# A change to a kernel

A Trainium2 kernel in raw Bass. Each change is traced through the code before it is run; then its result is given, and at the end why.

## The inputs

From the reference program:

~~~python
D_MODEL = 1024
BATCH = 1
SEQ = 256
DEPTH = 2
EPS = 1e-6
ROPE_THETA = 10000.0
D_FF = 2816
GDN_HEADS = 4
GDN_DK = 128
GDN_DV = 128
GDN_CONV = 4
GDN_CHUNK = 64
RET_HEADS = 4
RET_DK = 64
RET_DV = 128
RET_CHUNK = 64
DIL_HEADS = 4
DIL_DH = 128
DIL_PATTERNS = ((128, 1), (512, 4), (2048, 16))
DIFF_HEADS = 4
DIFF_DK = 64
DIFF_DV = 128
Q_BLOCK = 128
GDN_QK_W = GDN_HEADS * GDN_DK
GDN_V_W = GDN_HEADS * GDN_DV
GDN_CONV_W = 2 * GDN_QK_W + GDN_V_W
RET_QK_W = RET_HEADS * RET_DK
RET_V_W = RET_HEADS * RET_DV
IN0_SPLITS = (GDN_CONV_W, GDN_V_W, GDN_HEADS, GDN_HEADS, RET_QK_W, RET_QK_W, RET_V_W, RET_V_W)
IN0_W = sum(IN0_SPLITS)
MIX0_W = GDN_V_W + RET_V_W
DIL_W = DIL_HEADS * DIL_DH
DIFF_QK_W = DIFF_HEADS * 2 * DIFF_DK
DIFF_V_W = DIFF_HEADS * DIFF_DV
IN1_SPLITS = (DIL_W, DIL_W, DIL_W, DIFF_QK_W, DIFF_QK_W, DIFF_V_W)
IN1_W = sum(IN1_SPLITS)
MIX1_W = DIL_W + DIFF_V_W
MEM_LEN = 256
GROUP_WIDTH = D_MODEL // 2
D_MIX = 3 * GROUP_WIDTH
MOBA_HEAD_DIM = 64
def setup_inputs(seed=0):
    out = dict(first_inputs(seed))
    for name, value in second_inputs(seed + 1).items():
        if name != "x":
            out[name + "_2"] = value
    return out
def setup_inputs(seed=0):
    import zlib
    import numpy as np
    out = dict(_drawn_inputs(seed))
    spreads = {}
    factors = {'l0_ffn1_norm': 3.757,
     'l0_gdn_norm': 5.034,
     'l0_ffn2_norm': 6.21,
     'l1_ffn1_norm': 6.699,
     'l1_mix_norm': 3.939,
     'l1_lambda_q1': 5.287,
     'l1_lambda_k1': 7.792,
     'l1_lambda_q2': 4.146,
     'l1_lambda_k2': 7.163,
     'l1_diff_norm': 6.354,
     'l1_ffn2_norm': 8.0,
     'norm_g_2': 4.076,
     'moba_q_norm_2': 8.0,
     'moba_k_norm_2': 8.0,
     'hgrn_lb_logits_2': 3.26,
     'hgrn_o_norm_2': 6.318,
     'mem_norm_g_2': 8.0,
     'mem_q_norm_2': 8.0,
     'mem_k_norm_2': 8.0}
    for name, (base, spread) in spreads.items():
        noise = np.random.default_rng([zlib.crc32(name.encode()), seed]).standard_normal(out[name].shape)
        drawn = base * np.exp(spread * noise) if base else spread * noise
        out[name] = jnp.asarray(drawn.astype(out[name].dtype))
    for name, factor in factors.items():
        out[name] = (out[name] * factor).astype(out[name].dtype)
    return out
~~~

## The kernel

This version passes the check below. Parts that the changes do not touch are left out, as marked.

~~~python
import math
from contextlib import ExitStack
import numpy as np
import concourse.bass as bass
from concourse import mybir
F32 = mybir.dt.float32
F32R = mybir.dt.float32r
I32 = mybir.dt.int32
U32 = mybir.dt.uint32
ALU = mybir.AluOpType
ACT = mybir.ActivationFunctionType
AX = mybir.AxisListType.X
P = 128
SEQ = 256
TILES = SEQ // P
D = 1024
DC = D // P
D_FF = 2816
UPW = 256
UPS = D_FF // UPW
PANEL = DC * UPW
QUARTER = PANEL // 4
SLOTS = 3
# ... lines 24 to 29 left out
COUNTS = [("ffn0", 3 * UPS), ("in0", 14), ("out0", 4), ("ffn1", 3 * UPS), ("ffn2", 3 * UPS),
          ("in1", 12), ("out1", 4), ("ffn3", 3 * UPS), ("mem0", 4), ("in2_0", 20), ("out2_0", 6),
          ("mem1", 4), ("in2_1", 20), ("out2_1", 6)]
BASE = {}
PANELS = 0
for _name, _n in COUNTS:
    BASE[_name] = PANELS
# ... lines 37 to 53 left out
def tables():
    i = np.arange(P)
    part, free = i[:, None], i[None, :]
# ... lines 57 to 122 left out
LATE = {name: (BASE[name] + N_OF[name] + SLOTS - 1, min(BASE[name] + N_OF[name] + SLOTS, PANELS)) for name in DOWNS}
UNCOUNTED = {"out_part", "half", "half_hi", "half_lo", "gate_first", "up_first", "first_hi", "first_lo", "ffn_down", "logs", "split_hi", "split_lo", "ffn", "panel", "load", "store"}
PAIRS = DC // 2
FIRST_SLOT = {"mem0": 0, "pre0": 8, "mem1": 4, "pre1": 0}
# ... lines 127 to 129 left out
def lagged(steps, units):
    return sum(rounds(steps, units), [])
def merge(*chains):
    return [sum((c[i] for c in chains if i < len(c)), []) for i in range(max(map(len, chains)))]
def weave(chain, pieces, places):
    out, rest = [], []
    pieces = sorted(zip(places, range(len(pieces)), pieces))
    for i, r in enumerate(chain):
        out += r + rest
        rest = []
        while pieces and pieces[0][0] <= i:
            out += rest
            first, *rest = pieces.pop(0)[2]
            out.append(first)
# ... lines 144 to 150 stand in the diff
        late = [half_split(s, 1) for s in rest if s[1] in HALVED]
    out[-1] += late
    return out
HALVED = {"split_hi": "half_hi", "split_lo": "half_lo"}
def half_split(step, part):
    e, kind, (n,) = step
    return e, HALVED[kind], (n, part)
NORM_COLS = [("pe", "cn_sum", 1), ("act", "cn_sq", 0), ("act", "cn_rstd", 1), ("dve", "cn_use", 1)]
ATTEND = [("pe", "turn_p", 2), ("pe", "scores", 0), ("pe", "attend", 3), ("act", "p_cols", 2), ("dve", "divide", 1),
# ... lines 160 to 163 left out
NORM_ROPE = NORM_COLS + [("pe", "swap", 2), ("dve", "rope", 2)]
BESIDE_0 = [0, 0, 1, 2, 2, 4, 5, 6, 7, 8, 9, 11, 13, 15, 17, 19]
BESIDE_1 = [0, 0, 1, 1, 2, 3, 4, 5]
# ... lines 167 to 172 stand in the diff
        out += [("act", "split_hi", (n,)), ("dve", "split_lo", (n,))]
    return out
def square_sums(tag):
# ... lines 176 to 179 left out
    before = RESIDUALS.get(tag)
# ... lines 181 to 188 left out
def mem_turns(a):
    return [("pe", "turn_x", ("mem0", b)) for b in (a, a + 1)] + columns("mem0", a) + columns("mem0", a + 1)
def norm_steps(tag):
    before = RESIDUALS.get(tag, "")
# ... lines 193 to 195 left out
def panel_steps(name, extra=None, start=0, stop=None):
    return sum(panel_list(name, extra, start, stop), [])
def panel_list(name, extra=None, start=0, stop=None):
    all_ = []
    for k in range(start, N_OF[name] if stop is None else stop):
        out = []
# ... lines 202 to 208 stand in the diff
            out += splits(n + SLOTS)[:1 if n + SLOTS == late[0] - 1 else 2]
        out += (extra or {}).get(k, [])
    return all_
def ffn_tail(f, tag):
    b = BASE[f"ffn{f}"]
    out = []
    for p in range(FFN_LOOP, len(FFN_PARTS)):
# ... lines 216 to 218 left out
        if p < len(FFN_PARTS) - 2:
            out += splits(b + p + SLOTS)
        elif p == len(FFN_PARTS) - 2:
            out.append(("act", "split_hi", (b + p + SLOTS,)))
        if FFN_PARTS[p][0] == "both":
            out += norm_pairs(tag, (0,))
        if FFN_PARTS[p] == ("late", 4):
# ... lines 226 to 228 left out
        if FFN_PARTS[p] == ("late", 1) and f == 3:
# ... lines 230 to 255 left out
def delta_tail():
# ... lines 257 to 261 left out
    act = [("y", 2, 0), ("t_again", 2, 0), ("y", 2, 1), ("t_again", 2, 1), ("evacuate", "in0", 13), ("half_hi", o + 1, 0), ("half_hi", o + 1, 1), ("cn_sq", ("ro", 0)), ("v_new", 0),
           ("cn_rstd", ("ro", 0)), ("state_copy",), ("half_hi", o + 2, 0), ("cn_sq", ("ro", 1)), ("v_new", 1), ("cn_rstd", ("ro", 1)),
           ("half_hi", o + 2, 1), ("cn_sq", ("do", 0)), ("cn_sq", ("do", 1)), ("cn_rstd", ("do", 0)), ("cn_rstd", ("do", 1)),
# ... lines 265 to 281 left out
                     ("pe", "level", r - 2), ("dve", "level_in", r - 2)] if 0 <= v < 8])
    return out + [[("pe", "hgrn_out", (l, g)) for g in (0, 1)]], ahead
def paired_heads(l):
    out = [[] for _ in range(16)]
    pair = lambda p, *steps: [(e, k, ((f"moba{l}", h),)) for e, k in steps for h in (2 * p, 2 * p + 1)]
    norm = lambda kind, *groups: [("pe" if kind == "cn_sum" else "dve" if kind == "cn_use" else "act", kind, ((f"sq{l}", g),)) for g in groups]
    out[0] += pair(0, ("pe", "scores")) + [("act", "evacuate", (f"in2_{l}", 19))] + norm("cn_sq", 0, 1) + norm("cn_sum", 0, 1)
    for p in range(4):
        a, b, c = 2 * p, 2 * p + 1, 2 * p + 2
        out[a] += pair(p, ("dve", "mask_max"), ("act", "exp"))
        if p in (0, 1):
            out[a] += norm("cn_rstd", p)
        if p in (1, 2):
            out[a] += norm("cn_use", p - 1)
        out[b] += pair(p + 1, ("pe", "scores")) if p < 3 else [("pe", "scores", ((f"matt{l}", h),)) for h in (0, 1)]
        out[b] += pair(p, ("pe", "turn_p"), ("dve", "divide"), ("act", "p_cols"))
        out[c] += pair(p, ("pe", "attend"))
    single = lambda h, *steps: [(e, k, ((f"matt{l}", h),)) for e, k in steps if 0 <= h < 4]
    for r in range(4 + 2):
        out[8 + r] += single(r, ("dve", "mask_max"), ("act", "exp")) + single(r - 1, ("dve", "divide"))
        out[8 + r] += (single(r + 1, ("pe", "scores")) if r else []) + single(r - 1, ("pe", "turn_p"), ("act", "p_cols")) + single(r - 2, ("pe", "attend"))
    return out
def last_mixer(l):
# ... lines 305 to 317 left out
        chains += [[[]] * (h + 1) + [[load]]]
    if l:
        chains += [[[]] * (h + 7) + sum(([[("pe", "turn_back", (b,)), ("act", "rows_back", (b,))], []] for b in range(PAIRS)), [])]
    places = [n + r for r in BESIDE_2]
# ... lines 322 to 328 stand in the diff
def late_splits(name):
    n = BASE[name] + N_OF[name]
    return splits(n + 1, n + 2)
def y_splits(l, b):
# ... lines 333 to 337 left out
def mem_norm(l):
    tag = f"mem{l}"
    return [("pool", "load", (tag,))] + row_stats(tag, 0) + row_stats(tag, 1) + \
        [("dve", "scale", (tag, t)) for t in (0, 1)] + [("pe", "turn_x", (tag, b)) for b in range(PAIRS)]
def all_columns(tag):
    return sum((columns(tag, b) for b in range(PAIRS)), [])
def scaled(tag):
    return sum(([("dve", "norm_x", (tag, b))] + columns(tag, b) for b in range(PAIRS)), [])
def order():
# ... lines 347 to 383 left out
    ropes = [[(e, k, (("r128", g),)) for g in pair for e, k, _ in ROPE] for pair in ((0, 2), (1, 3))]
    heads = rounds(SCORES_FIRST, [("dif", h) for h in range(4)] + [("dil", h) for h in range(4)])
    pair = lambda *steps: [(e, k, (("fo", g),)) for e, k in steps for g in (0, 1)]
    norms = [pair(("act", "cn_sq")), pair(("pe", "cn_sum"), ("act", "cn_rstd"), ("dve", "cn_use"))]
# ... lines 388 to 392 left out
    first, *others = panel_list("mem0")
    out += norm_steps("final") + first
    out += [("pe", "norm_sum", ("final",)), ("act", "rstd", ("final",)), others[0][0]]
    out += [(e, k, a) for b in range(PAIRS) for e, k, a in
            (("dve", "final_x", (2 * b,)), ("dve", "final_x", (2 * b + 1,)), ("act", "sq", ("pre0", b)))] + square_sums("pre0")
    out += others[0][1:]
    for l in range(2):
        if l:
            out += [("pe", "norm_sum", ("pre1",)), ("act", "rstd", ("pre1",))] + others[0]
# ... lines 402 to 409 stand in the diff
            beside[1] = beside[1] + [("dve", "angle", ())]
            beside[3] = [("act", "sines", ())]
        out += panel_steps(f"in2_{l}", beside, 0, 4) + [("act", "logs", ())] + last_mixer(l)
        if l == 0:
            turns = [("pe", "turn_x", ("mem1", b)) for b in range(PAIRS)]
            out += panel_steps("out2_0", {1: [("dve", "scale", ("mem1", t)) for t in (0, 1)]}, 0, 4) + turns + all_columns("mem1") + panel_steps("out2_0", None, 4)
            first, *others = panel_list("mem1")
            out += [(e, k, a) for b in range(PAIRS) for e, k, a in (("dve", "residual", ("out2_0", b)), ("act", "sq", ("pre1", b)))]
            out += square_sums("pre1") + late_splits_of("out2_0") + first
# ... lines 419 to 432 left out
def at(engine, kind, *args):
    return COUNT_AT[engine, kind, args]
def build(nc, x_in, mem_in, pos_in, panels, gains, small_in, tab0, tab1, tab2, tab3, out):
    with ExitStack() as ctx:
        def sb(name, shape, dt=F32):
            return ctx.enter_context(nc.sbuf_tensor(name, shape, dt))
        def sem(name):
            return ctx.enter_context(nc.semaphore(name))
        raw = sb("raw", [P, SLOTS, PANEL])
# ... lines 442 to 445 left out
        act_hi, act_lo = act_two[:, :, 0], act_two[:, :, 1]
        g_two = sb("g_two", [P, 4, 2, SEQ], F32R)
        pair = sb("pair", [P, 2048])
# ... lines 449 to 459 left out
        ps = ctx.enter_context(nc.psum_tensor("ps", [P, 8, 512], F32))
# ... lines 461 to 547 left out
        r_c, ab_s = stat[:, 102:104], stat[:, 104:120]
        zero4 = stat[:, 97:98]
        lbd, lbn, lbl = stat[:, 4:12], stat[:, 12:20], stat[:, 20:28]
        done = {e: sem(f"{e}_done") for e in ("pe", "act", "dve", "pool")}
        pe_done, act_done, dve_done, pool_done = (done[e] for e in ("pe", "act", "dve", "pool"))
        act_chain, dve_chain = sem("act_chain"), sem("dve_chain")
        panel_loaded = [sem(f"panel_loaded_{i}") for i in range(SLOTS)]
        panel_hi, panel_lo, panel_used = sem("panel_hi"), sem("panel_lo"), sem("panel_used")
        gate_added, gate_scaled = sem("gate_added"), sem("gate_scaled")
        silu_done, silu_scaled, up_added = sem("silu_done"), sem("silu_scaled"), sem("up_added")
        gate_read, gate_hi, gate_ready = sem("gate_read"), sem("gate_hi"), sem("gate_ready")
        first_hi, first_lo = sem("first_hi"), sem("first_lo")
        upper_hi = sem("upper_hi")
        upper_order = [a[0] for e, k, a in ORDER if (e, k) == ("act", "half_hi") and a[1] == 0]
        x_loaded = [sem(f"x_loaded_{b}") for b in range(PAIRS)]
        first_loaded = [[sem(f"first_loaded_{n}_{b}") for b in range(PAIRS - 1)] + [panel_loaded[n]] for n in (0, 1)]
        loads = ["gains", "const"] + [a[0] for e, k, a in ORDER if k == "load"]
# ... lines 565 to 570 stand in the diff
        for g in range(2):
            ropes["r64", g] = (rqk[:, 2 * g:2 * g + 2], tab(1, "swap64"), tab(1, "cos64"), tab(1, "sin64"), 3 - g, evac("in0", 11))
        for g in range(4):
            ropes["r128", g] = (cqk[:, 2 * g:2 * g + 2], tab(2, "swap128"), tab(2, "cos128"), tab(2, "sin128"), 6 + g // 2,
                                evac("in1", 4 + g))
            ropes["r64b", g] = (dqk[:, 2 * g:2 * g + 2], tab(2, "swap64"), tab(2, "cos64"), tab(2, "sin64"), 6 + g // 2,
                                evac("in1", g))
# ... lines 578 to 581 left out
        rope_index = {a[0]: i for i, a in enumerate(rope_list)}
        def bank_of(name, k):
            return 4 + (BASE[name] + k) % 2
# ... lines 585 to 622 left out
        att_list = [a[0] for e, k, a in ORDER if k == "scores"]
        att_index = {u: i for i, u in enumerate(att_list)}
# ... lines 625 to 630 left out
        def score_bank(unit, m, back=False):
# ... lines 632 to 634 left out
                return 1 if two(unit) or (i and two(att_list[i - 1])) else 2
            return m if two(unit) else i % 2
        def spans(full):
            return [(0, 256), (256, 512)] if full else [(0, 128), (128, 384)]
# ... lines 639 to 645 stand in the diff
            dest["in0", 8 + k] = (blocks(rg, k), "cols", ACT.Copy)
            dest["in0", 10 + k] = (blocks(rqk, k), "cols", ACT.Copy)
            dest["in0", 12 + k] = (rows(rv, k), "rows", ACT.Copy)
            dest["in1", 8 + k] = (rows(dv, k), "rows", ACT.Copy)
            dest["in1", 10 + k] = (rows(cv, k), "rows", ACT.Copy)
            for l in range(2):
                dest[f"in2_{l}", k] = (blocks(fh, k), "cols", ACT.Copy)
                dest[f"in2_{l}", 2 + k] = (blocks(qh, k), "cols", ACT.Silu)
                dest[f"in2_{l}", 4 + k] = (rows(ih, k), "rows", ACT.Copy)
                dest[f"in2_{l}", 16 + k] = (blocks(qm, k), "cols", ACT.Copy)
                dest[f"in2_{l}", 18 + k] = (rows(mo_v, k), "rows", ACT.Copy)
                dest[f"mem{l}", k] = (blocks(km, k), "cols", ACT.Copy)
                dest[f"mem{l}", 2 + k] = (rows(vm, k), "rows", ACT.Copy)
# ... lines 659 to 665 left out
                dest[f"in2_{l}", 10 + k] = (blocks(z2, k), "cols", ACT.Copy)
        def sum_bank(tag):
            return 0 if tag in ("ffn0", "ffn3") else 7
        def part_of(n):
# ... lines 670 to 676 stand in the diff
            a = 8 + 2 * i if i < 2 else 4
            return act_two[:, a:a + 2] if i in (0, 1, UPS - 1) else g_two[:, 2 * (i % 2):2 * (i % 2) + 2]
        def blocks_again(k):
            return g_two[:, 0:4] if k == 2 else act_two[:, 8:12]
        def g_of(i):
            return g_kept[:, i - 2] if 2 <= i < 8 else pair[:, 1024:1536]
# ... lines 683 to 688 left out
        def slot_of(tag, c):
            return (c + 4) % DC if tag == "ffn1" else (FIRST_SLOT.get(tag, 0) + c) % 12
        def turned(tag, b):
            if tag == "mem0":
                return ps[:, b]
            return ps[:, (0 if tag == "ffn0" else 4) + b]
        def rows_of(tag):
            return mem0_rows if tag == "mem0" else xn_rows
# ... lines 697 to 726 left out
        def out_block(l, b):
            first = (FIRST_SLOT[f"pre{l}"] + (b if b < 4 else b - 4)) % 12
# ... lines 729 to 737 left out
        def load_quarter(engine, n, b):
            c = slice(QUARTER * b, QUARTER * b + QUARTER)
            engine.dma_start(raw[:, n, c], panels[n][:, c]).then_inc(first_loaded[n][b], 16)
        @block.sync
        def _(sp):
            sp.dma_start(const[:], tab0).then_inc(loaded["const"], 16)
            sp.dma_start(gain_rows, gains).then_inc(loaded["gains"], 16)
            for b in range(PAIRS):
                c = slice(SEQ * b, SEQ * b + SEQ)
                sp.dma_start(xn_rows[:, :, c], x_in[:, :, c]).then_inc(x_loaded[b], 16)
                load_quarter(sp, 0, b)
            for b in range(PAIRS):
                load_quarter(sp, 1, b)
            def load_panel(n):
                if n >= SLOTS:
                    sp.wait_ge(panel_lo, n - SLOTS + 1)
                s, (kind, i, b) = n % SLOTS, part_of(n)
                if kind in ("early", "late"):
                    a = 0 if kind == "early" else D // 2
                    for m in range(2):
# ... lines 758 to 763 stand in the diff
                        source = b + (n - b + 2) % 4
                    if b in (BASE["in2_0"], BASE["in2_1"]) and n - b < 4:
                        source = b + (n - b + 2) % 4
                    sp.dma_start(raw[:, s], panels[source]).then_inc(panel_loaded[s], 16)
# ... lines 768 to 770 left out
        def _(pool):
            def load(tag):
                if tag == "tab1":
                    pool.wait_ge(panel_used, 2)
                if tag in last_use:
                    pool.wait_ge(done[last_use[tag][0]], at(*last_use[tag]))
                to, of_ = places[tag]
                pool.dma_start(to, of_).then_inc(loaded[tag], 16)
# ... lines 779 to 792 left out
            def add(tag, b):
# ... lines 794 to 796 left out
                nc.gpsimd.tensor_tensor(pair[:, 0:512], pair[:, 0:512], pair[:, 512 * b:512 * b + 512], ALU.add).then_inc(pool_done, 1)
# ... lines 798 to 805 left out
        def _(pe):
            def three(o, l, r, start, stop, shared=False):
                pe.matmul(o, l[0], r[0], start=start, stop=False, skip_group_check=shared)
                pe.matmul(o, l[0], r[1], start=False, stop=False, skip_group_check=shared)
                return pe.matmul(o, l[1], r[0], start=False, stop=stop, skip_group_check=shared)
            def weight(slot, c, a, n, width):
                return [w[:, slot, c * width + a:c * width + a + n] for w in (w_hi, w_lo)]
            def product(slot, bank, form, half, c, first, shared, slots=range(DC)):
                o = ps[:, bank, SEQ * half:SEQ * (half + 1)]
                a = slots[c]
                if form == "cols":
                    l = weight(slot, c, P * half, P, UPW)
                    r = [act_hi[:, a, :], act_lo[:, a, :]]
                else:
                    l = [act_hi[:, a, P * half:P * half + P], act_lo[:, a, P * half:P * half + P]]
                    r = weight(slot, c, 0, UPW, UPW)
                return three(o, l, r, first, c == DC - 1, shared)
            def up(slot, bank, form, n, j=None, step=0, parts=(0, 1), slots=range(DC)):
                pe.wait_ge(panel_lo, of(j, n + 1, step))
# ... lines 825 to 830 stand in the diff
                pe.wait_ge(panel_lo, n + 1)
                if tag.startswith("mem"):
                    pe.wait_ge(dve_done, at("dve", "x_lo", tag, 7 if tag == "mem0" else 3))
                for c in range(DC):
                    pe.wait_ge(dve_done, at("dve", "x_lo", tag, c))
                    for half in (0, 1):
                        ins = product(slot, bank, form, half, c, c == 0 and half == 0, True, [slot_of(tag, i) for i in range(DC)])
                ins.then_inc(panel_used, 1)
            def up_two(slot, bank, n, j=None, step=0, slots=range(DC), tag=None, columns=range(DC)):
                if n > 1:
                    pe.wait_ge(panel_lo, of(j, n + 1, step))
                for c in columns:
                    if n < 2 and c % 2 == 0:
                        pe.wait_ge(first_lo if c < DC - 2 else panel_lo, 3 * n + c // 2 + 1 if c < DC - 2 else n + 1)
                    if tag:
                        pe.wait_ge(dve_done, at("dve", "x_lo", tag, c))
                    w = [weight(slot, c, P * half, P, UPW) for half in (0, 1)]
                    for half in (0, 1):
                        pe.matmul(grid(ps[:, bank + half], 2), w[half][0], act_two[:, slots[c]], start=c == 0, stop=False)
                    for half in (0, 1):
                        ins = pe.matmul(ps[:, bank + half, 0:SEQ], w[half][1], act_hi[:, slots[c]], start=False, stop=c == DC - 1)
                if columns[-1] == DC - 1:
                    ins.then_inc(panel_used, 1)
            def down(slot, parts, first, last, n, bank=0, pieces=range(DC)):
                pe.wait_ge(panel_lo, n + 1)
# ... lines 856 to 862 left out
                if pieces[-1] == DC - 1:
                    ins.then_inc(panel_used, 1)
            def down_rows(slot, parts, first, last, n):
                pe.wait_ge(panel_lo, n + 1)
# ... lines 867 to 874 left out
                ins.then_inc(panel_used, 1)
# ... lines 876 to 897 left out
            def ffn(f):
                b, c = BASE[f"ffn{f}"], f * UPS
                for p in range(2, FFN_LOOP):
# ... lines 901 to 910 left out
                    else:
                        if (f, i) == (0, 0):
                            pe.wait_ge(dve_done, at("dve", "keep_x", PAIRS - 1))
                        pe.wait_ge(panel_lo, b + p + 1)
                        pe.wait_ge(gate_ready, c + 2 * i + 2)
                        down_half(f, p, 0, [blocks_of(2 * i), blocks_of(2 * i + 1)], range(4), i == 0, False).then_inc(panel_used, 1)
# ... lines 917 to 919 left out
            def ffn_down(f, p):
                kind, i = FFN_PARTS[p]
                c = f * UPS
                pe.wait_ge(panel_lo, BASE[f"ffn{f}"] + p + 1)
                if kind == "both":
                    pe.wait_ge(gate_ready, c + UPS)
                    down_half(f, p, 0, [blocks_of(UPS - 1)], (0, 2), False, True)
                    down_half(f, p, 1, [blocks_of(UPS - 1)], (1, 3), False, False).then_inc(panel_used, 1)
                else:
# ... lines 929 to 932 left out
                    down_half(f, p, 1, g, range(4), i == 0, p == len(FFN_PARTS) - 1).then_inc(panel_used, 1)
            def panel(name, k, parts=(0, 1), pieces=range(DC)):
                n = BASE[name] + k
                if name.startswith("out"):
# ... lines 937 to 944 left out
                    else:
                        b = ((2 * k + 8) % 12 + FIRST_SLOT["pre" + name[-1]]) % 12
                    parts = (act_hi[:, b:b + 2], act_lo[:, b:b + 2])
                    if name == "out2_1":
                        down_rows(n % SLOTS, parts, k == 0, k == N_OF[name] - 1, n)
                    else:
                        down(n % SLOTS, parts, k == 0, k == N_OF[name] - 1, n, 2 if name == "out0" else 0, pieces)
                else:
# ... lines 953 to 958 stand in the diff
                    elif name.startswith("in2"):
                        pe.wait_ge(act_done, at("act", "evacuate", "mem" + name[-1], k + 2))
                    if k:
                        up(n % SLOTS, bank_of(name, k), dest[name, k][1], n, parts=parts, slots=[slot_of(tag, i) for i in range(DC)])
                    else:
                        up_by_column(n % SLOTS, bank_of(name, k), dest[name, k][1], n, tag)
            def half_panel(name, k, half):
                panel(name, k, (half,))
            def out_part(name, k, a, b):
                panel(name, k, pieces=range(a, b))
            def turn_gains():
# ... lines 970 to 972 left out
                for c in range(DC):
                    ins = pe.transpose(ps[:, 7, n * c:n * c + n], gain_rows[:, P * c:P * c + P], ident[0:n, 0:n])
                ins.then_inc(pe_done, 1)
            def turn_x(tag, b):
                if tag == "ffn0":
                    pe.wait_ge(x_loaded[b], 16)
                else:
                    pe.wait_ge(dve_done, at("dve", "scale", tag, 1))
# ... lines 981 to 999 left out
            def norm_sum(tag):
# ... lines 1001 to 1005 left out
                pe.matmul(o, cst("ones"), pair[:, SEQ:2 * SEQ], start=False, stop=True).then_inc(pe_done, 1)
# ... lines 1007 to 1011 left out
            def ab_mm():
# ... lines 1013 to 1015 left out
                pe.wait_ge(panel_lo, n + 1)
# ... lines 1017 to 1021 left out
                used.then_inc(panel_used, 1)
# ... lines 1023 to 1122 left out
            def ret_out(h):
                pe.wait_ge(dve_done, at("dve", "ret_decay", h))
                pe.wait_ge(act_done, at("act", "evacuate", "in0", 13))
                weighted(ps[:, 4 + h // 2, SEQ * (h % 2):SEQ * (h % 2) + SEQ], rv[:, 0, P * h:P * h + P], rv[:, 1, P * h:P * h + P],
                         ret_p[h][:, 0:SEQ], ret_p[h][:, SEQ:384]).then_inc(pe_done, 1)
            def swap(unit):
                values, matrix, _, _, bank, ready = ropes[unit]
                pe.wait_ge(done[ready[0]], at(*ready))
# ... lines 1131 to 1140 left out
            def cn_sum(unit):
                src, ones, _, _, _, _, _, bank, _ = norms[unit]
                pe.wait_ge(act_done, at("act", "cn_sq", unit))
# ... lines 1144 to 1147 left out
                if unit[0][:2] == "sq":
                    pe.wait_ge(act_done, at("act", "evacuate", "in2_" + unit[0][2], 18 + unit[1]))
                pe.matmul(ps[:, bank], ones, sq[norm_index[unit] % 2], start=True, stop=True).then_inc(pe_done, 1)
            def scores(unit):
                maps, _, _, full, _, _, _, ready = atts[unit]
                pe.wait_ge(done[ready[0]], at(*ready))
# ... lines 1154 to 1177 left out
                else:
                    ins = pe.transpose(bank[:, SEQ:384], p[:, second + P:second + SEQ], ident)
                ins.then_inc(pe_done, 1)
            def attend(unit):
# ... lines 1182 to 1187 stand in the diff
                    pe.wait_ge(dve_done, at("dve", "cn_use", ("ho" + unit[0][4:], 1)))
                    pe.wait_ge(act_done, at("act", "evacuate", "in2_" + unit[0][4:], 19))
                if unit[0].startswith("matt") and unit[1] % 2 == 0:
                    pe.wait_ge(dve_done, at("dve", "gate_out", ("moba" + unit[0][4:], unit[1] // 2)))
# ... lines 1192 to 1230 left out
        def _(act):
# ... lines 1232 to 1236 left out
            def split_hi(n, j=None, step_=0):
                s = n % SLOTS
                act.wait_ge(panel_loaded[s], 16 * loads_of(n))
                if n >= SLOTS:
                    act.wait_ge(panel_used, of(j, n - SLOTS + 1, step_))
                nc.scalar.activation(w_hi[:, s], raw[:, s], ACT.Copy).then_inc(panel_hi, 1)
            def half_hi(n, part):
                s, h = n % SLOTS, PANEL // 2
                if part == 0:
                    act.wait_ge(panel_loaded[s], 16 * loads_of(n))
                    act.wait_ge(panel_used, n - SLOTS + 1)
                c = slice(h * part, h * part + h)
                nc.scalar.activation(w_hi[:, s, c], raw[:, s, c], ACT.Copy).then_inc(panel_hi if part else upper_hi, 1)
            def first_hi_(n, b):
                c = slice(QUARTER * b, QUARTER * b + QUARTER)
                act.wait_ge(first_loaded[n][b], 16)
                nc.scalar.activation(w_hi[:, n, c], raw[:, n, c], ACT.Copy).then_inc(first_hi if b < PAIRS - 1 else panel_hi, 1)
# ... lines 1254 to 1262 left out
            def again_hi(f, k):
                p = next(p for p, part in enumerate(FFN_PARTS) if AGAIN.get(part) == k)
                act.wait_ge(panel_used, BASE[f"ffn{f}"] + p + 1)
# ... lines 1266 to 1277 left out
            def row_rstd(tag, t):
                step(nc.scalar.activation(rstd[:, t:t + 1], sumsq[:, 2 * t + 1:2 * t + 2], ACT.Ln, bias=half_mean[:, t:t + 1],
                                          scale=1 / D))
                nc.scalar.activation(rstd[:, t:t + 1], rstd[:, t:t + 1], ACT.Exp, scale=-0.5).then_inc(act_done, 1)
            def sq_(tag, b):
                src, (e, *ready) = squared(tag, b)
                act.wait_ge(done[e], at(e, *ready))
                if tag == "ffn0":
                    act.wait_ge(dve_done, at("dve", "x_lo", tag, 2 * b + 1))
                nc.scalar.activation(grid(pair[:, 512 * b:512 * b + 512], 2), src, ACT.Square).then_inc(act_done, 1)
            def rstd_(tag):
                act.wait_ge(pe_done, at("pe", "norm_sum", tag))
                step(nc.scalar.activation(r_b[:], ps[:, sum_bank(tag), 0:SEQ], ACT.Ln, bias=cst("eps"), scale=1 / D))
                nc.scalar.activation(r_b[:], r_b[:], ACT.Exp, scale=-0.5).then_inc(act_done, 1)
            def x_hi(tag, c):
                src, (e, *ready) = column_of(tag, c)
                act.wait_ge(done[e], at(e, *ready))
                if tag == "ffn0":
                    act.wait_ge(dve_done, at("dve", "gain_cols"))
                if tag == "mem0":
                    act.wait_ge(panel_used, BASE["ffn3"] + (FFN_LOOP if c < 4 else FFN_LOOP + 2))
                if tag == "mem1":
                    act.wait_ge(panel_used, BASE["out2_0"] + (2 if c < 4 else 4))
                if tag == "pre0" and c >= 4:
                    act.wait_ge(panel_used, BASE["mem0"] + N_OF["mem0"])
                if tag == "pre1":
                    act.wait_ge(panel_used, BASE["out2_0"] + N_OF["out2_0"] if c < 4 else BASE["mem1"] + N_OF["mem1"])
                nc.scalar.activation(act_hi[:, slot_of(tag, c)], src, ACT.Copy, scale=gain_col(tag, c)).then_inc(act_done, 1)
            def rows_back(b):
                act.wait_ge(pe_done, at("pe", "turn_back", b))
                act.wait_ge(pe_done, at("pe", "hgrn_out", 1, 1))
# ... lines 1309 to 1323 stand in the diff
                e, *ready = evac(name, k)
                act.wait_ge(done[e], at(e, *ready))
                for z in (z0, rg) if name == "in0" else (z2[:, 0:4], z2[:, 4:8], z2[:, 8:12]):
                    ins = nc.scalar.activation(z, z, ACT.Silu)
                ins.then_inc(act_done, 1)
            def tap(p):
                act.wait_ge(pool_done, at("pool", "zero"))
                act.wait_ge(loaded["small"], 16)
                act.wait_ge(dve_done, at("dve", "evacuate", "in0", p))
                for i in range(2):
                    b = 2 * p + i
                    ins = nc.scalar.activation(conv_out(b), raw_qkv[:, b, 4:260], ACT.Copy, scale=sm("conv", 4 * b + 3))
# ... lines 1336 to 1343 left out
            def ab_exp():
                act.wait_ge(dve_done, at("dve", "ab_scale"))
                nc.scalar.activation(grid(b_exp, 2), grid(ab_s, 2)[:, :, 0:4], ACT.Exp, scale=-1.0).then_inc(act_done, 1)
# ... lines 1347 to 1361 left out
            def copy_back(to, bank, n=4):
                return nc.scalar.activation(to, grid(ps[:, bank], n), ACT.Copy).then_inc(act_done, 1)
# ... lines 1364 to 1387 left out
            def cn_sq(unit):
                src, *_, ready = norms[unit]
                act.wait_ge(done[ready[0]], at(*ready))
# ... lines 1391 to 1393 left out
                nc.scalar.activation(grid(sq[norm_index[unit] % 2], 2), src, ACT.Square).then_inc(act_done, 1)
            def cn_rstd(unit):
                _, _, inv, _, _, _, _, bank, _ = norms[unit]
                i = norm_index[unit]
                act.wait_ge(pe_done, at("pe", "cn_sum", unit))
# ... lines 1399 to 1401 left out
                nc.scalar.activation(rs[i % 2], rs[i % 2], ACT.Exp, scale=-0.5).then_inc(act_done, 1)
# ... lines 1403 to 1421 left out
            def y_hi(l, b):
                act.wait_ge(dve_done, at("dve", "gate_out", (f"moba{l}" if b < 4 else f"matt{l}", b // 2 % 4)))
                act.wait_ge(panel_used, BASE[f"in2_{l}"] + N_OF[f"in2_{l}"])
                nc.scalar.activation(act_hi[:, out_block(l, b)], z2[:, b:b + 2], ACT.Copy).then_inc(act_done, 1)
# ... lines 1426 to 1458 left out
        def _(dve):
# ... lines 1460 to 1472 left out
            def half_lo(n, part):
# ... lines 1474 to 1480 left out
                if part:
                    ins.then_inc(panel_lo, 1)
            def first_lo_(n, b):
# ... lines 1484 to 1488 left out
                tt(w_lo[:, n, c], raw[:, n, c], w_hi[:, n, c].bitcast(F32), ALU.subtract).then_inc(first_lo if b < PAIRS - 1 else panel_lo, 1)
            def split_lo(n, j=None, step_=0):
                s = n % SLOTS
                dve.wait_ge(panel_hi, of(j, n + 1, step_))
                tt(w_lo[:, s], raw[:, s], w_hi[:, s].bitcast(F32), ALU.subtract).then_inc(panel_lo, 1)
            def ffn(f):
                b, c = BASE[f"ffn{f}"], f * UPS
                for p in range(FFN_LOOP):
                    kind, i = FFN_PARTS[p]
                    if kind == "gate":
                        a = gate_bank(f, i)
                        dve.wait_ge(panel_used, b + p + 1)
# ... lines 1501 to 1508 left out
                    elif kind == "up":
                        a = up_bank(f, i)
                        dve.wait_ge(panel_used, b + p + 1)
# ... lines 1512 to 1538 left out
            def residual(name, b):
                if b < PAIRS - 1:
                    dve.wait_ge(bank_ready, 3 * DOWNS.index(name) + b + 1)
                else:
                    dve.wait_ge(panel_used, BASE[name] + N_OF[name])
# ... lines 1544 to 1549 left out
            def last_rows(t, half):
                if (t, half) != (TILES - 1, 1):
                    dve.wait_ge(bank_ready, 3 * DOWNS.index("out2_1") + 2 * t + half + 1)
                else:
                    dve.wait_ge(panel_used, BASE["out2_1"] + N_OF["out2_1"])
                c = slice(512 * half, 512 * half + 512)
                finish(tt(x_rows[:, t, c], ps[:, 2 * t + half], x_rows[:, t, c], ALU.add))
            def scale(tag, t):
                dve.wait_ge(act_done, at("act", "row_rstd", "mem0", t))
# ... lines 1559 to 1575 left out
            def x_lo(tag, c):
                src, _ = column_of(tag, c)
# ... lines 1578 to 1580 left out
            def evacuate(name, k):
                to, _, _ = dest[name, k]
                dve.wait_ge(panel_used, BASE[name] + k + 1)
# ... lines 1584 to 1682 left out
            def cn_use(unit):
                src, _, _, k, to, gate, b, _, _ = norms[unit]
# ... lines 1685 to 1693 left out
            def gate_out(unit):
                gate, bank, last = gates[unit]
                dve.wait_ge(pe_done, at("pe", "attend", last))
                src = grid(ps[:, bank], 2)
# ... lines 1698 to 1705 left out
            def mask_max(unit):
                maps, _, _, full, mask, _, k, _ = atts[unit]
                i = att_index[unit]
                dve.wait_ge(pe_done, at("pe", "scores", unit))
                if i >= 2:
                    dve.wait_ge(pe_done, at("pe", "turn_p", att_list[i - 2]))
                for m in range(len(maps)):
                    for q, (a, b) in enumerate(spans(full)):
                        to, s = probs[:, i % 2, m, a:b], ps[:, score_bank(unit, m), a:b]
# ... lines 1715 to 1764 left out
            def f_abs(l):
                dve.wait_ge(act_done, at("act", "evacuate", f"in2_{l}", 1))
# ... lines 1767 to 1800 left out
            def gap_f(l, v):
                if v >= 2:
                    dve.wait_ge(pool_done, at("pool", "k_level", l, v - 2))
                to = dec_f[v % 2]
# ... lines 1805 to 1840 left out
def kernel(**inputs):
# ... lines 1842 to 1864 left out
    panels = np.stack(stream)
# ... lines 1866 to 1898 left out
~~~

## The check

Each version is built for the chip and then run in the instruction-level simulator with its race detector on. The run must end, and the outputs must be finite and agree with the reference within bounds. A version can fail by a data race, a semaphore race, a deadlock, NaN or inf, wrong values, a read of memory that it has not written, or a refusal by the build. The simulator fills memory that was never written with NaN and refuses most reads of bytes that still belong to an earlier tile. The race detector takes semaphore waits and drains, with what follows from them, as order. Queue order serves between TensorE's matmuls and transposes, except in the row-tile case below; on another engine it does not order a compute instruction's write after an earlier compute instruction's read, whatever the distance. It also counts as data races, when nothing orders them, two engines on one PSUM bank and 32-partition quadrant, reads included; two matmuls from different row tiles of one tiling mode into one bank and quadrant; and two Pool instructions in which different Q7 cores both read or both write the same 16 partitions, the cores being counted from each operand's start partition. A wait on an engine's compute instruction covers its earlier compute instructions. Most reads of SBUF or PSUM bytes last written under another tensor's name are refused, padding included.

## Change 1, to the kernel above

~~~diff
--- before.py
+++ after.py
@@ -144,7 +144,7 @@
     return out + rest + sum((p[2] for p in pieces), [])
 def halves(panels):
     out, late = [], []
-    panels = panels[:-2] + [[x for x in p[:2] if x[1] in ("panel", "evacuate")] for p in panels[-2:]]
+    panels = panels[:-2] + [[x for x in p if x[1] in ("panel", "evacuate")] for p in panels[-2:]]
     for (_, _, args), *rest in panels:
         now = [half_split(s, 0) if s[1] in HALVED else s for s in rest]
         out += [[("pe", "half", (*args, 0)), *late], [("pe", "half", (*args, 1)), *now]]
@@ -167,6 +167,9 @@
 BESIDE_2 = [-13, -13, -12, -12, -11, -11, -10, -10, -9, -9, -8, -8, -7, -7, -6, -6, -5, -5, -4, -4, -3, -3, -2, -2,
             -1, 0, 1, 2, 3, 4, 5, 6]
 EVACUATED_BY_DVE = {("in0", k) for k in range(12)}
+WIDE = [("in0", 12), ("in1", 8), ("in1", 10), ("mem0", 2), ("in2_0", 4), ("in2_0", 18), ("mem1", 2), ("in2_1", 4), ("in2_1", 18)]
+def wide_of(name, k):
+    return next(((i, k - first) for i, (m, first) in enumerate(WIDE) if m == name and first <= k < first + 2), None)
 def late_splits_of(before):
     out = [("dve", "split_lo", (LATE[before][0] - 1,))]
     for n in range(*LATE[before]):
@@ -202,7 +205,10 @@
         all_.append(out)
         n = BASE[name] + k
         out.append(("pe", "panel", (name, k)))
-        if not name.startswith("out"):
+        wide = wide_of(name, k)
+        if wide:
+            out += [("act", "evacuate", (name, k - 1)), ("act", "evacuate", (name, k))][:2 * wide[1]]
+        elif not name.startswith("out"):
             out.append(("dve" if (name, k) in EVACUATED_BY_DVE else "act", "evacuate", (name, k)))
         late = LATE.get(name, (0, 0))
         if n + SLOTS < PANELS and not late[0] <= n + SLOTS < late[1]:
@@ -322,7 +328,7 @@
     if l:
         places[:4] = [0, 1, 2, 2]
     panels = panel_list(f"in2_{l}", None, 4)
-    panels[-1] = [x for x in panels[-1] if x[1] != "evacuate"]
+    panels[-1].remove(("act", "evacuate", (f"in2_{l}", 19)))
     out = weave(merge(*chains), halves(panels), places)
     return (out + late_splits(f"in2_{l}") + [("dve", "gate_out", ((f"matt{l}", g),)) for g in (0, 1)]
             + y_splits(l, 8) + y_splits(l, 10))
@@ -402,8 +408,8 @@
         out += others[1]
         if not l:
             out += [("pe", "norm_sum", ("pre0",)), ("act", "rstd", ("pre0",))]
-        product, evacuate, *late = others[2]
-        out += [product] + scaled(f"pre{l}") + [evacuate] + late
+        product, *late = others[2]
+        out += [product] + scaled(f"pre{l}") + late
         square, total = [[(e, k, ((f"sk{l}", g),)) for g in (0, 1)] for e, k in (("act", "cn_sq"), ("pe", "cn_sum"))]
         beside = {0: square[:1], 1: total[:1] + square[1:], 2: total[1:] + [("dve", "f_abs", (l,))], 3: []}
         if l == 0:
@@ -565,6 +571,7 @@
         loaded = {n: sem(f"loaded_{n}") for n in loads}
         stored = sem("stored")
         bank_ready = sem("bank_ready")
+        wide_ready = sem("wide_ready")
         def evac(name, k):
             return ("dve" if (name, k) in EVACUATED_BY_DVE else "act", "evacuate", name, k)
         ropes = {}
@@ -639,7 +646,7 @@
         dest = {}
         for k in range(6):
             dest["in0", k] = (raw_qkv[:, 2 * k:2 * k + 2, 4:260], "cols", ACT.Copy)
-        rows = lambda r, k: r[:, :, UPW * k:UPW * (k + 1)]
+        rows = lambda r, k: r[:, k]
         blocks = lambda r, k: r[:, 2 * k:2 * k + 2]
         for k in range(2):
             dest["in0", 6 + k] = (blocks(z0, k), "cols", ACT.Copy)
@@ -670,7 +677,10 @@
             name = next(m for m, k in COUNTS if BASE[m] <= n < BASE[m] + k)
             return (*FFN_PARTS[n - BASE[name]], BASE[name]) if name.startswith("ffn") else (None, 0, BASE[name])
         def loads_of(n):
-            return sum(2 if part_of(m)[0] in ("early", "late") else 1 for m in range(n % SLOTS, n + 1, SLOTS))
+            return sum(2 if part_of(m)[0] in ("early", "late") or wide_panel(m) else 1 for m in range(n % SLOTS, n + 1, SLOTS))
+        def wide_panel(n):
+            name = next(m for m, k in COUNTS if BASE[m] <= n < BASE[m] + k)
+            return wide_of(name, n - BASE[name])
         def gate_bank(f, i):
             return 0 if f in (1, 2) and i == 0 else 4
         def blocks_of(i):
@@ -758,6 +768,12 @@
                         to = raw[:, s, 1024 * m:1024 * m + 1024].rearrange("p (c d) -> p c d", c=2)
                         low = panels[b + 6 * i + 3 * m + 4].rearrange("p (c d) -> p c d", c=2)
                         sp.dma_start(to, low[:, :, a:a + D // 2]).then_inc(panel_loaded[s], 16)
+                elif wide_panel(n):
+                    part = wide_panel(n)[1]
+                    for m in range(2):
+                        to = raw[:, s].rearrange("p (c m d) -> p c m d", c=4, m=2)[:, :, m]
+                        of_ = panels[n - part + m].rearrange("p (c d) -> p c d", c=DC)[:, 4 * part:4 * part + 4]
+                        sp.dma_start(to, of_).then_inc(panel_loaded[s], 16)
                 else:
                     source = {"gate": b + 3 * i - 1 if i else b, "up": b + 3 * i if i else b + 1, "both": b + 3 * UPS - 1, None: n}[kind]
                     if b == BASE["out0"]:
@@ -825,6 +841,21 @@
                 for half in parts:
                     for c in range(DC):
                         ins = product(slot, bank, form, half, c, c == 0, False, slots)
+                if parts[-1] == 1:
+                    ins.then_inc(panel_used, 1)
+            def up_wide(slot, name, k, n, parts, slots):
+                pe.wait_ge(panel_lo, n + 1)
+                part = wide_of(name, k)[1]
+                for t in parts:
+                    if not part:
+                        e, *read = evac(name, k - 2 + t)
+                        pe.wait_ge(done[e], at(e, *read))
+                    for c in range(4):
+                        a = slots[4 * part + c]
+                        l = [act_hi[:, a, P * t:P * t + P], act_lo[:, a, P * t:P * t + P]]
+                        ins = three(ps[:, bank_of(name, k - part + t)], l, weight(slot, c, 0, 512, 512), part == 0 and c == 0, part == 1 and c == 3)
+                    if part and t == 0:
+                        ins.then_inc(wide_ready, 1)
                 if parts[-1] == 1:
                     ins.then_inc(panel_used, 1)
             def up_by_column(slot, bank, form, n, tag):
@@ -953,6 +984,9 @@
                     if (name, k) in (("in0", 0), ("in0", 1), ("in1", 0), ("in1", 1), ("mem0", 0), ("mem0", 1)):
                         pe.wait_ge(dve_done, at("dve", "residual", {"in0": "ffn0", "in1": "ffn2", "mem0": "ffn3"}[name], 2))
                     tag = {"in0": "mix0", "in1": "mix1", "in2_0": "pre0", "in2_1": "pre1"}.get(name, name)
+                    if wide_of(name, k):
+                        up_wide(n % SLOTS, name, k, n, parts, [slot_of(tag, i) for i in range(DC)])
+                        return
                     if k >= 2:
                         e, *read = evac(name, k - 2)
                         pe.wait_ge(done[e], at(e, *read))
@@ -1182,6 +1216,8 @@
                 _, v, o, full, *_ = atts[unit]
                 i = att_index[unit]
                 pe.wait_ge(act_done, at("act", "p_cols", unit))
+                if unit == ("dif", 0):
+                    pe.wait_ge(act_done, at("act", "evacuate", "in1", 9))
                 if unit in (("dil", 0), ("dil", 2)):
                     pe.wait_ge(act_done, at("act", "evacuate", "in1", 11))
                 if unit[0].startswith("moba") and unit[1] == 0:
@@ -1309,15 +1345,20 @@
                 nc.scalar.activation(x_rows[:, :, SEQ * b:SEQ * b + SEQ], grid(ps[:, back_bank(b)], 2), ACT.Copy).then_inc(act_done, 1)
             def evacuate(name, k):
                 to, form, func = dest[name, k]
-                act.wait_ge(panel_used, BASE[name] + k + 1)
+                wide = wide_of(name, k)
+                if wide and wide[1] == 0:
+                    act.wait_ge(wide_ready, wide[0] + 1)
+                else:
+                    act.wait_ge(panel_used, BASE[name] + k + 1)
                 if name.startswith("in2") and k >= 16:
                     act.wait_ge(dve_done, at("dve", "gap_f" if k < 18 else "q_level", int(name[4]), 7))
                 src = grid(ps[:, bank_of(name, k)], 2)
+                if wide:
+                    src = ps[:, bank_of(name, k)]
                 if form == "rows" and name in ("in0", "in1"):
                     act.wait_ge(dve_done, at("dve", "rstd_cols", "mix" + name[2]))
-                    for t in range(TILES):
-                        ins = nc.scalar.activation(to[:, t], src[:, t], func, scale=r_c[:, t:t + 1])
-                    ins.then_inc(act_done, 1)
+                    t = wide[1]
+                    nc.scalar.activation(to, src, func, scale=r_c[:, t:t + 1]).then_inc(act_done, 1)
                 else:
                     nc.scalar.activation(to, src, func).then_inc(act_done, 1)
             def silu(name, k):
~~~

### Trace

**Step 1. Hunks in order.**
- `halves`: the last two panels keep every panel and evacuate step.
- `WIDE`, `wide_of`: nine pairs of "rows" panels.
- `panel_list`: the first of a pair emits no evacuate; the second emits both.
- `last_mixer`: removes only `("act","evacuate",(in2_l,19))`.
- `order`: mem panel 3 unpacks as `product, *late`.
- New semaphore `wide_ready`.
- `rows` becomes `r[:, k]`, a row tile.
- `loads_of` counts 2 for wide panels.
- `load_panel`: two DMAs into `raw[:, s]`.
- `up_wide` and its call, on banks 4 and 5.
- `attend`: a wait for `("dif", 0)`.
- ACT `evacuate`: new wait, source and scale.

**Step 2. Panel bytes.** PANEL is 8*256 = 2048. The target `"p (c m d)"` with c=4, m=2 gives d=256. The source is chunks `4*part:4*part+4` of `panels[n - part + m]`, shape [P,4,256], equal to the target. For part 1, m=0 reads panel n-1 and m=1 reads panel n. `weight(slot, c, 0, 512, 512)` then takes c*512 to c*512+512, both column halves of one K chunk. The highest end is 3*512+512 = 2048, in bounds. Do the source permutations matter? They apply to out0 and to in2 with n-b < 4; wide in2 panels are 4, 5, 18, 19, so none is touched.

**Step 3. Load semaphore.** Two DMAs add 32, and `loads_of` counts 2 for the same n, because `wide_panel` returns a non-empty tuple even for `(0, 0)`. The next load of the slot waits `panel_lo >= n - SLOTS + 1`, which follows the split of the earlier contents, so increments of two generations do not mix. `split_hi` and `half_hi` part 0 both use `loads_of`; half part 1 follows part 0 on the queue.

**Step 4. Products.** For part 0, t=0 writes `bank_of(name, k)` and t=1 `bank_of(name, k+1)`, with start at c=0. Part 1 has k one larger, and `k - part + t` gives the same banks; chunks 4 to 7 come from `slots[4 + c]`, with stop at c=3. Each output is 512 fp32, one bank. Start clears only its own bank, and each bank has one such group. Operands are F32R pieces in SBUF, as elsewhere.

**Step 5. PSUM reuse before the pair.** Part 0 waits `evac(name, k - 2 + t)`. For in0 12 these are evacuations 10 and 11 on DVE; for in1 10, 8 and 9; for mem 2, 0 and 1; for in2 18, 16 and 17. Each matches the parity of its bank. After a pair, in2 panel 6 waits evacuation 4 and panel 7 waits 5. The mem to in2 handoff waits evacuation k+2 of mem; mem has four panels, so the banks match.

**Step 6. Evacuation of the first tile.** `wide_ready` rises on the last t=0 matmul of part 1. PE meets the pairs as in0, in1 8, in1 10, mem0, in2_0 4, in2_0 18, mem1, in2_1 4, in2_1 18: the order of `WIDE`. The wait `wide[0] + 1` is therefore exact. The Trainium skill's PSUM page makes two engines in one bank and quadrant an error; here ACT reads the t=0 bank while PE writes the t=1 bank, which differs. Tile 1 waits `panel_used` for k. The target `r[:, k]` and source `ps[:, bank]` are both [P,512], and the scale `r_c[:, t:t+1]` belongs to that row tile. One count is posted per evacuation, as `COUNT_AT` assumes.

**Step 7. Halved panels in `last_mixer`.** k=4 gives half(4,0), half(4,1) and splits; k=5 gives halves and then evacuations 4 and 5. Last trip: k=19 keeps evacuation 18, and 19 stands in `paired_heads` `out[0]`. `weave` delays a piece's rest past the next round's steps (`out += r + rest`). half(19,1) has place n+6, so evacuation 18 may follow evacuation 19 in ACT order if `out[0]` is round n+7. Does `attend` of moba 0 then read `mo_v` tile 0 too early? Its wait on evacuation 19 would not cover 18, but `p_cols` is in `out[1]`, a round later, and `pe.wait_ge(act_done, at("act", "p_cols", unit))` covers it.

**Step 8. Cycle there?** `cn_sum` of sq 0 waits evacuation 18, now late. ACT ahead of it has evacuation 19 and two `cn_sq`. Evacuation 19 needs `panel_used` from half(19,1), already on PE. The `cn_sq` waits in left-out lines are not visible here. Evacuation 18 needs only `wide_ready` and `q_level` 7. No printed line closes a cycle.

**Step 9. mem panel 3.** `late` now starts with evacuations 2 and 3, after `scaled`. `x_hi` for pre0 c >= 4 waits for all mem0 panels used; panel 3 is already on PE and part 1 waits only for its own split. The later evacuations block only in2 panels 0 and 1, issued afterwards.

**Step 10. Consumers that need both tiles.** Formerly evacuation k gave half the columns; now it gives one row tile. `ret_out` waits in0 13, `dil` waits in1 11, `moba` waits in2 19, and `dif` 0 gains in1 9. Later heads follow on the in-order PE queue. Would the dif wait deadlock? It would if PE meets `attend` before panel 9; the placing of heads is left out, though `heads` is a separate list built after the ropes. Readers of `ih` and `vm` are in left-out lines.

**Step 11. in0 13.** `delta_tail` lists `("evacuate","in0",13)` by hand, so the generated one must be absent or stripped somewhere left out. Were it stripped by dropping every evacuate of k=13, evacuation 12 would vanish and `rv` tile 0 would stay unwritten. `last_mixer` had exactly such a filter and was changed for this reason; the in0 site is not visible and cannot be charged.

**Step 12. Weighing.** Layout, load counts, banks, semaphore order and shapes agree. The riskiest access is the read of `mo_v` tile 0 in `attend` of moba 0, closed by the `p_cols` wait. Remaining doubt lies in the left-out in0 ordering and the readers of `ih`. The forecast is a pass.

Verdict before the run: it passes the check (chance of passing: 77 in 100).

### Result

The version deadlocked.

~~~text
DeadlockException: Deadlock detected!
simulate(): machine quiescent with 10 timeline(s) still parked — deadlock:
  Core 0: PE waits for ACT, ACT waits for PE.
  Core 0: PE is stuck at I-8717 (Matmult, kernel.py:1184): act_done (Sem101) is 267 and must be >= 269. ACT I-12204 (Activation, kernel.py:1443) would add 1, but comes 2 instructions after I-12201, where ACT is stuck; 137 more instructions would add to it.
  Core 0: ACT is stuck at I-12201 (EventSemaphore, just before kernel.py:1442): pe_done (Sem100) is 140 and must be >= 141. PE I-8717 (Matmult, kernel.py:1184) would add 1, but PE is stuck at it; 105 more instructions would add to it.
  Core 0: DVE is stuck at I-15103 (EventSemaphore, just before kernel.py:1760): pe_done (Sem100) is 140 and must be >= 143. PE I-8717 (Matmult, kernel.py:1184) would add 1, but PE is stuck at it; 105 more instructions would add to it.
  Core 0: PL is stuck at I-694 (TensorTensor, kernel.py:813): act_done (Sem101) is 267 and must be >= 306. ACT I-12204 (Activation, kernel.py:1443) would add 1, but comes 2 instructions after I-12201, where ACT is stuck; 137 more instructions would add to it.
  Core 0: SP is stuck at I-502 (DMACopy, kernel.py:783): panel_lo (Sem110) is 191 and must be >= 192. DVE I-15231 (TensorTensor, kernel.py:1534) would add 1, but comes 95 instructions after I-15103, where DVE is stuck; 34 more instructions would add to it.
~~~

## Trying a fix

PE is stuck at the matmul of `cn_sum`, which for unit `("sq0", 0)` waits for evacuation 18 of `in2_0`: `act_done` 269, with 267 reached. ACT is stuck inside `cn_rstd` of that unit, waiting for `pe_done` 141, which this matmul would post. `paired_heads` puts `cn_rstd` of group 0 into `out[0]` too, because `p` and `a` are 0. Its Exp is count 268; evacuation 18 is 269. The change attached evacuation 18 to half(19,1), and `weave` emits that rest after the whole next round, likely `out[0]`. Step 8 overlooked `cn_rstd`. Evacuation 18 must precede it on ACT. Listing it before 19 in `out[0]` fixes the order whatever the places; both evacuations must then leave the last panel. `l` 1 shares both lines.

~~~diff
--- before.py
+++ after.py
@@ -292,5 +292,5 @@
     pair = lambda p, *steps: [(e, k, ((f"moba{l}", h),)) for e, k in steps for h in (2 * p, 2 * p + 1)]
     norm = lambda kind, *groups: [("pe" if kind == "cn_sum" else "dve" if kind == "cn_use" else "act", kind, ((f"sq{l}", g),)) for g in groups]
-    out[0] += pair(0, ("pe", "scores")) + [("act", "evacuate", (f"in2_{l}", 19))] + norm("cn_sq", 0, 1) + norm("cn_sum", 0, 1)
+    out[0] += pair(0, ("pe", "scores")) + [("act", "evacuate", (f"in2_{l}", k)) for k in (18, 19)] + norm("cn_sq", 0, 1) + norm("cn_sum", 0, 1)
     for p in range(4):
         a, b, c = 2 * p, 2 * p + 1, 2 * p + 2
@@ -329,5 +329,5 @@
         places[:4] = [0, 1, 2, 2]
     panels = panel_list(f"in2_{l}", None, 4)
-    panels[-1].remove(("act", "evacuate", (f"in2_{l}", 19)))
+    panels[-1] = [x for x in panels[-1] if x[1] != "evacuate"]
     out = weave(merge(*chains), halves(panels), places)
     return (out + late_splits(f"in2_{l}") + [("dve", "gate_out", ((f"matt{l}", g),)) for g in (0, 1)]
~~~

Evacuation 18 now runs before both squares and before `cn_rstd`, so `cn_sum` can start and post the count ACT needs. Its own waits, `wide_ready` and `q_level` 7, are met no later than those of evacuation 19. Each evacuation still occurs once per layer, and `COUNT_AT` presumably follows the order. Remaining risk is what the deadlock hid: left-out readers of `vm`, those of `ih` in `l` 1, and values never yet compared. Chance of passing: 82 in 100.

The patched version passed the check.

The run confirms that the order of evacuation 18 was the fault, and that no second fault hid behind it in the check; the patched version was not run on a chip. The patch cures the deadlock and keeps the wide panels. The placing of the delayed rest behind `out[0]` was called likely because it rests on left-out lines, but the message settles the order that matters: ACT is held before count 268, and PE waits for count 269. `halves` could instead issue evacuation 18 beside half(19,0), which posts its `wide_ready`; that was not tried.

## Why change 1 failed

An engine's queue is in order, so a step held at a wait holds everything listed behind it. A producer must therefore stand ahead of any step on its engine that waits, directly or through another engine, for the consumer of that producer. The rule comes from the code and the message. Before the change evacuation 18 travelled with panel 18, ahead of panel 19's pieces. On a chip (not run) the same waits could never be met, so the failing version would hang too.

The trace in hindsight. Step 8 went wrong. It asked the right question, then listed ACT's work ahead as "evacuation 19 and two `cn_sq`" and took that list as complete.

The printed `paired_heads` adds more to the same round: `out[a] += pair(p, ("dve", "mask_max"), ("act", "exp"))` and, for `p` = 0, `norm("cn_rstd", p)`. Step 7 had already allowed evacuation 18 to fall behind evacuation 19, so writing out the full round in ACT order would have shown the cycle before the run. Step 8's conclusion that no printed line closes a cycle is therefore false: the waits in the printed `cn_sum` and `cn_rstd` close it once evacuation 18 stands behind that round.

Step 8's remark that evacuation 18 needs only `wide_ready` and `q_level` 7 describes its own waits and omits the queue in front of it. Step 7 tested only `attend`, and step 12 therefore named the wrong risk, the `mo_v` read.

To carry over. When a change moves a producer later in an engine's queue, list every step that now stands ahead of it on that engine, the whole round included. Check whether any of them waits for a consumer of that producer.
